# A change to a kernel

A Trainium2 kernel in raw Bass. Each change is traced through the code before it is run; then its result is given, and at the end why.

## The inputs

From the reference program:

~~~python
D_MODEL = 1024
BATCH = 1
SEQ = 512
DEPTH = 2
CHUNK = 64
N_META = 16
N_MIXERS = 2
D_FF = 4 * D_MODEL
EPS = 1e-6
M_HEADS = 8
M_DQK = D_MODEL // (2 * M_HEADS)
M_DV = D_MODEL // M_HEADS
M_QK = M_HEADS * M_DQK
M_V = M_HEADS * M_DV
M_IN = 2 * M_QK + 2 * M_V + 2 * M_HEADS
M_CHUNK = 64
A_HEADS = 8
A_DH = D_MODEL // (2 * A_HEADS)
A_DV = 2 * A_DH
Q_BLOCK = 128
SUBLN_EPS = 1e-5
N_MLSTM = (DEPTH + 1) // 2
N_DIFF = DEPTH // 2
kernel_name = "hybrid_mlstm_diffattn_stream_encoder"
_drawn_inputs = setup_inputs
def setup_inputs(seed: int = 0) -> dict:
    key = jax.random.key(seed)
    ks = jax.random.split(key, 16)
    nrm = jax.random.normal
    f32 = jnp.float32
    x = nrm(ks[0], (BATCH, SEQ, D_MODEL), f32)
    meta_tokens = nrm(ks[1], (N_META, D_MODEL), f32)
    norm_gains = 1.0 + 0.02 * nrm(ks[2], (DEPTH, 2, D_MODEL), f32)
    mlstm_w_in = nrm(ks[3], (N_MLSTM, D_MODEL, M_IN), f32) * D_MODEL ** -0.5
    ig_bias = 0.1 * nrm(ks[4], (N_MLSTM, M_HEADS), f32)
    fg_bias = jnp.linspace(3.0, 6.0, M_HEADS, dtype=f32)[None, :] + 0.1 * nrm(ks[5], (N_MLSTM, M_HEADS), f32)
    mlstm_b_gate = jnp.concatenate([ig_bias, fg_bias], axis=-1)
    mlstm_head_gain = 1.0 + 0.02 * nrm(ks[6], (N_MLSTM, M_V), f32)
    mlstm_w_out = nrm(ks[7], (N_MLSTM, M_V, D_MODEL), f32) * M_V ** -0.5
    diff_w_in = nrm(ks[8], (N_DIFF, D_MODEL, 3 * D_MODEL), f32) * D_MODEL ** -0.5
    diff_lambda = 0.1 * nrm(ks[9], (N_DIFF, 4, A_DH), f32)
    diff_head_gain = 1.0 + 0.02 * nrm(ks[10], (N_DIFF, A_HEADS * A_DV), f32)
    diff_w_out = nrm(ks[11], (N_DIFF, A_HEADS * A_DV, D_MODEL), f32) * (A_HEADS * A_DV) ** -0.5
    mlp_w_up = nrm(ks[12], (DEPTH, D_MODEL, D_FF), f32) * D_MODEL ** -0.5
    mlp_w_down = nrm(ks[13], (DEPTH, D_FF, D_MODEL), f32) * D_FF ** -0.5
    final_gain = 1.0 + 0.02 * nrm(ks[14], (D_MODEL,), f32)
    return {"x": x, "meta_tokens": meta_tokens, "norm_gains": norm_gains,
            "mlstm_w_in": mlstm_w_in, "mlstm_b_gate": mlstm_b_gate,
            "mlstm_head_gain": mlstm_head_gain, "mlstm_w_out": mlstm_w_out,
            "diff_w_in": diff_w_in, "diff_lambda": diff_lambda,
            "diff_head_gain": diff_head_gain, "diff_w_out": diff_w_out,
            "mlp_w_up": mlp_w_up, "mlp_w_down": mlp_w_down, "final_gain": final_gain}
def setup_inputs(seed=0):
    import zlib
    import numpy as np
    out = dict(_drawn_inputs(seed))
    spreads = {}
    factors = {'mlstm_head_gain': 5.08, 'diff_lambda': 8.0, 'diff_head_gain': 7.245, 'final_gain': 2.853}
    for name, (base, spread) in spreads.items():
        noise = np.random.default_rng([zlib.crc32(name.encode()), seed]).standard_normal(out[name].shape)
        drawn = base * np.exp(spread * noise) if base else spread * noise
        out[name] = __import__('jax').numpy.asarray(drawn.astype(out[name].dtype))
    for name, factor in factors.items():
        out[name] = (out[name] * factor).astype(out[name].dtype)
    return out
~~~

## The kernel

This version passes the check below. Parts that the changes do not touch are left out, as marked.

~~~python
from contextlib import ExitStack
import math
import concourse.bass as bass
from concourse import mybir
ALU = mybir.AluOpType
ACT = mybir.ActivationFunctionType
AX = mybir.AxisListType
F32 = mybir.dt.float32
F32R = mybir.dt.float32r
BF16 = mybir.dt.bfloat16
ds = bass.ds
P = 128
# ... lines 13 to 16 left out
HALF = T // 2
CB = D // P
FF = 4096
GROUPS = FF // D
HEADS = 8
# ... lines 22 to 38 left out
ALL = [(0, HALF), (HALF, HALF)]
SEQ = [(NMETA, X)]
B_SUM = 6
B_S0, B_ND = 2, 6
QSPLIT = 256
PIECES = [(0, 0, 256, B_S0, 0), (1, 128, 256, B_S0, 256),
# ... lines 45 to 47 left out
DCOL = [sum(q[2] - q[1] for q in PIECES[:n]) for n in range(len(PIECES) + 1)]
DW = DCOL[-1]
D_FULL = DCOL[-2]
# ... lines 51 to 57 left out
TILES0 = [(0, 128), (128, 128), (256, 128), (384, 128), (512, 16)]
TILES1 = [(16, 128), (144, 128), (272, 128), (400, 128), (0, 16)]
def wait(eng, sem, value):
    if not isinstance(value, int) or value > 0:
        eng.wait_ge(sem, value)
def heads_loop(eng, lead, step, tail=1):
    pairs = (HEADS - 1 - lead) // 2
    for h in range(-lead, 1):
        step(h, h % 2, h // 2)
    with eng.Fori(0, pairs) as i:
        step(i * 2 + 1, 1, i)
        step(i * 2 + 2, 0, i + 1)
    for h in range(2 * pairs + 1, HEADS + tail):
        step(h, h % 2, h // 2)
def exists(h):
    return not isinstance(h, int) or 0 <= h < HEADS
def program(nc, a, out):
    with ExitStack() as ctx:
# ... lines 76 to 86 left out
        def new(name, shape, dt=F32):
            return place(name, shape, dt, cursor, limit)
        h = new("h", [P, CB, T])
        y_at = cursor[0]
        yh = new("yh", [P, CB, T], F32R)
        yl = new("yl", [P, CB, T], F32R)
        y_end = a_at = cursor[0]
        ah = new("ah", [P, CB, T], F32R)
        al = new("al", [P, CB, T], F32R)
        a_end = cursor[0]
        wh = new("wh", [P, RING, CB, P], F32R)
        wl = new("wl", [P, RING, CB, P], F32R)
        raw = new("raw", [P, RAW, CB, 2 * P])
        tbuf = new("tbuf", [P, T])
        abuf = new("abuf", [P, T])
        acc = new("acc", [P, T])
        rb = new("rb", [P, T])
# ... lines 104 to 110 stand in the diff
        eps_s = new("eps_s", [P, 1])
        bias_i = new("bias_i", [HEADS, 1])
        bias_f = new("bias_f", [64, 1])
        stat = new("stat", [P, 2, 8])
        lam = new("lam", [P, 8])
        ucol = new("ucol", [P, 5, HEADS])
        neg_row = new("neg_row", [1, P], BF16)
        one_row = new("one_row", [1, 64], BF16)
# ... lines 119 to 125 left out
        qkf, vf0, nf = (place(n, [P, T], F32, w0, limit) for n in ("qkf", "vf0", "nf"))
        sqh, sql = (place(n, [P, T], F32R, w0, limit) for n in ("sqh", "sql"))
        dmat = place("dmat", [P, DW], F32, w0, limit)
        phi, plo = (place(n, [P, DW], F32R, w0, limit) for n in ("phi", "plo"))
# ... lines 130 to 133 left out
        ks, qhs, qls, vh, vl, of, mbc, nmbc = (
            [place(f"{name}{par}", shape, dt, w0, limit) for par in range(2)]
            for name, shape, dt in (("ks", [P, T], F32R), ("qhs", [P, T], F32R), ("qls", [P, T], F32R),
                                    ("vh", [P, 5, P], F32R), ("vl", [P, 5, P], F32R), ("of", [P, T], F32), ("mbc", [P, T], F32),
# ... lines 138 to 141 left out
        gi, gb, gu, gm, gnm = (place(n, [HEADS, T], F32, w0, a_end) for n in ("gi", "gb", "gu", "gm", "gnm"))
# ... lines 143 to 164 left out
        gate_rows = nc.dram_tensor("gate_rows", [2 * HEADS, T], F32).ap()
        def sem(name):
            return ctx.enter_context(nc.semaphore(name))
        def sems(names):
            return [sem(n) for n in names.split()]
        raw_in = [sem(f"raw_in{i}") for i in range(RAW)]
        mrow_in = [sem(f"mrow_in{i}") for i in range(2)]
        nrow_in = [sem(f"nrow_in{i}") for i in range(2)]
        small_in, gains_in, more_in, meta_come, lamv_in, m_sent, nm_sent, out_sent = sems("small_in gains_in more_in meta_come lamv_in m_sent nm_sent out_sent")
        ones_made, consts, ident_made, gain_t, gain_rd, gw_zero, gwh_done, gw_ready = sems(
            "ones_made consts ident_made gain_t gain_rd gw_zero gwh_done gw_ready")
        x_t, hx_rd, meta_t0, hm_rd = sems("x_t hx_rd meta_t0 hm_rd")
        split_hi, split_lo, unit_done, evac = sems("split_hi split_lo unit_done evac")
        h_ready, yh_done, y_ready, sq_done, acc_done, sum_done, ln_done, rb_ready = sems(
            "h_ready yh_done y_ready sq_done acc_done sum_done ln_done rb_ready")
        relu_done, sqa_done, ah_done, a_ready = sems("relu_done sqa_done ah_done a_ready")
# ... lines 181 to 188 stand in the diff
        lsig, w_done, hln_done, e_done, rs_rd, z_mul, zh_rd, z_ready = sems(
            "lsig w_done hln_done e_done rs_rd z_mul zh_rd z_ready")
        x_in = [sem(f"x_in{i}") for i in range(4)]
        unit_in = [sem(f"unit_in{i}") for i in range(3)]
        half_in = sem("half_in")
        qhi_done, qlo_done, khi_done, klo_done, v_t1, vt_rd1, meta_t, meta_rd = sems(
            "qhi_done qlo_done khi_done klo_done v_t1 vt_rd1 meta_t meta_rd")
        pv_done1, pv_rd1, ssq_done1, hln_done1, rs_rd1, z_mul1, zh_rd1 = sems(
# ... lines 197 to 200 left out
        rden_rd, e1_rd, attn_rd, at_t, at_rd = sems("rden_rd e1_rd attn_rd at_t at_rd")
        lam_dve, lam_act = sems("lam_dve lam_act")
        hg_done, fsum, fln, frs, fmul_act, fmul_dve = sems("hg_done fsum fln frs fmul_act fmul_dve")
# ... lines 204 to 206 left out
        def columns(w, c0, n):
            return w.rearrange("(k p) m -> p k m", p=P)[:, :, ds(c0, n)]
# ... lines 209 to 217 left out
        def _(sp):
# ... lines 219 to 224 left out
            sp.dma_start(bias_i[:, :], bg[0:HEADS, :]).then_inc(small_in, 16)
            sp.dma_start(bias_f[FG_ROW:FG_ROW + HEADS, :], bg[HEADS:2 * HEADS, :]).then_inc(small_in, 16)
            load_x(1)
            def load(slot, src, split=None):
                if split is not None:
                    sp.wait_ge(split_lo, split)
                sp.dma_start(raw[:, slot, :, :], src).then_inc(raw_in[slot], 16)
            def load_unit(slot, src, split):
                sp.wait_ge(split_lo, split)
# ... lines 234 to 237 left out
            def head0(h, split):
                for j in range(3):
                    if split is not None:
                        sp.wait_ge(split_lo, split + j)
# ... lines 242 to 258 left out
            def mlp(layer, base):
                up = a["mlp_w_up"][layer]
                down = a["mlp_w_down"][layer].rearrange("(g k p) m -> g p k m", k=CB, p=P)
                with sp.Fori(0, GROUPS) as g:
                    for j in range(4):
                        load(j % 2, columns(up, g * D + 256 * j, 256), g * 16 + (base + 2 * j - 2))
                    for j in range(4):
                        src = down[ds(g, 1), :, :, 256 * j:256 * j + 256].rearrange("g p k m -> p (g k) m")
                        load(j % 2, src, g * 16 + (base + 8 + 2 * j - 2))
            head0(0, None)
            with sp.Fori(1, HEADS) as i:
# ... lines 270 to 272 left out
            with sp.Fori(0, HEADS) as i:
# ... lines 274 to 283 left out
        def _(pool):
            nc.gpsimd.memset(ones, 1.0).then_inc(ones_made, 1)
            pool.wait_ge(ones_made, 1)
            nc.gpsimd.affine_select(out=ident[:, :], in_=ones, compare_op=ALU.is_equal, fill=0.0, base=0,
                                    pattern=[[-1, P]], channel_multiplier=1).then_inc(ident_made, 1)
            nc.gpsimd.memset(gwh[:, :, :].bitcast(F32), 0.0).then_inc(gw_zero, 1)
            nc.gpsimd.memset(gwl[:, :, :].bitcast(F32), 0.0).then_inc(gw_zero, 1)
            nc.gpsimd.memset(eps_d[:, :], EPS).then_inc(consts, 1)
            nc.gpsimd.memset(eps_s[:, :], SUBLN_EPS).then_inc(consts, 1)
            nc.gpsimd.memset(head_mean[:, :].bitcast(F32), 1.0 / P).then_inc(consts, 1)
# ... lines 294 to 308 stand in the diff
            pool.dma_start(gate_rows[HEADS:2 * HEADS, :], gnm[:, :]).then_inc(nm_sent, 16)
            pool.wait_ge(m_sent, 16)
            def m_row(n, p):
                pool.dma_start(mbc[p][:, :], gate_rows[ds(n, 1), :].broadcast_to([P, T])).then_inc(mrow_in[p], 16)
            def nm_row(n, p):
                pool.dma_start(nmbc[p][:, :], gate_rows[ds(n + HEADS, 1), :].broadcast_to([P, T])).then_inc(nrow_in[p], 16)
# ... lines 315 to 334 stand in the diff
                pool.wait_ge(sq_hi1, i + 1)
                nc.gpsimd.tensor_tensor(sql1[:, :], abuf[:, NMETA:T], sqh1[:, :].bitcast(F32),
                                        ALU.subtract).then_inc(sq_lo1, 1)
        @block.scalar
        def _(act):
            def copy(o, i, scale=1.0):
                return nc.scalar.activation(o, i, ACT.Copy, scale=scale)
            def split(u, k, layer):
                if isinstance(u, int) and u >= U_END:
                    return
                if k % 2 == 0:
                    missed = 16 * MISSED[layer][k // 2]
                    act.wait_ge(raw_in[k // 2], (u - k) * 4 + (16 - missed))
                wait(act, unit_done, u - RING + 1)
                copy(wh[:, k, :, :], raw[:, k // 2, :, P * (k % 2):P * (k % 2) + P]).then_inc(split_hi, 1)
            def split_unit(u, j, layer, head):
                act.wait_ge(unit_in[j], head * 16 + (CAME[layer][j] + 1) * 16)
                if layer == 0 and j == 0:
                    act.wait_ge(half_in, head * 16 + 16)
                wait(act, unit_done, u - 2)
                copy(wh[:, j, :, :], raw[:, j // 2, :, P * (j % 2):P * (j % 2) + P]).then_inc(split_hi, 1)
            def norm_prep(n, b, spans):
                t0 = spans[0][0]
                copy(yh[:, b, t0:T], h[:, b, t0:T], gains[:, 8 * n + b:8 * n + b + 1]).then_inc(yh_done, 1)
                wait(act, acc_done, 8 * n + b if n > 0 else b - 1)
                sq = tbuf if n == 0 and b % 2 else abuf
                nc.scalar.activation(sq[:, t0:T], h[:, b, t0:T], ACT.Square).then_inc(sq_done, 1)
            def norm_factor(n, spans, bank=B_SUM):
                act.wait_ge(sum_done, n + 1)
                src = ps[:, bank:bank + 2, 0:HALF] if len(spans) == 2 else ps[:, bank, 0:X]
                nc.scalar.activation(tokens(rb[:, :], spans), src, ACT.Ln, bias=eps_d[:, 0:1], scale=1.0 / D).then_inc(ln_done, 1)
                act.wait_ge(ln_done, n + 1)
                nc.scalar.activation(tokens(rb[:, :], spans), tokens(rb[:, :], spans), ACT.Exp, scale=-0.5).then_inc(rb_ready, 1)
# ... lines 368 to 370 left out
            for n, (name, first) in enumerate((("mlstm_head_gain", "l"), ("diff_head_gain", "l"), ("final_gain", ""))):
                src = a[name].rearrange("l (c p) -> (l c) p" if first else "(c p) -> c p", p=P)
# ... lines 373 to 377 left out
            for c in range(CB):
                act.wait_ge(hx_rd, c + 1)
                norm_prep(0, c, ALL)
                if c in (0, 2):
                    split_unit(c // 2, c // 2, 0, 0)
            split_unit(2, 2, 0, 0)
            norm_factor(0, ALL, 4)
            fg = slice(FG_ROW, FG_ROW + HEADS)
            act.wait_ge(gate_dve, 2)
            nc.scalar.activation(gabs[fg, :], gx[fg, :], ACT.Abs).then_inc(gate_act, 1)
            act.wait_ge(gate_act, 1)
# ... lines 389 to 399 stand in the diff
            def step0(hd, par, pair):
                n1, nxt = hd + 1, exists(hd + 1)
                first = isinstance(hd, int) and hd < 0
                if exists(hd):
                    wait(act, pv_done, hd)
                    for n, (c0, c1) in enumerate(P_CUTS):
# ... lines 406 to 411 stand in the diff
                if exists(hd):
                    act.wait_ge(evac, hd * 3 + 3)
                    wait(act, w_done, hd)
                    nc.scalar.activation(tbuf[:, :], of[par][:, :], ACT.Abs).then_inc(lsig, 1)
                    act.wait_ge(lsig, hd * 3 + 1)
                    nc.scalar.activation(tbuf[:, :], tbuf[:, :], ACT.Exp, scale=-1.0).then_inc(lsig, 1)
                    act.wait_ge(lsig, hd * 3 + 2)
                    nc.scalar.activation(tbuf[:, :], tbuf[:, :], ACT.Ln, bias=1.0).then_inc(lsig, 1)
                if nxt:
                    act.wait_ge(evac, n1 * 3 + 1)
                    wait(act, s_done, hd)
                    copy(ks[1 - par][0:64, :], qkf[64:128, :])
                    copy(qhs[1 - par][0:64, :], qkf[0:64, :])
                    copy(qhs[1 - par][64:128, :], qkf[0:64, :]).then_inc(stack_hi, 1)
                    if first:
                        act.wait_ge(u_t, 1)
# ... lines 428 to 437 stand in the diff
                    split(U_OUT0 + 3, 3, 0)
                if exists(hd):
                    act.wait_ge(pv_done, hd + 1)
                    wait(act, z_ready, hd)
                    wait(act, ssq_done, hd)
                    for b, t0, t1 in ((B_ND, 0, QSPLIT), (B_ND + 1, QSPLIT, T)):
                        copy(nf[:, t0:t1], ps[:, b, 0:t1 - t0], gains[:, ds(hd + 32, 1)])
                        last = nc.scalar.activation(abuf[:, t0:t1], ps[:, b, 0:t1 - t0], ACT.Square)
                    last.then_inc(num_rd, 1)
# ... lines 447 to 452 stand in the diff
                if exists(hd):
                    act.wait_ge(den_done, hd + 1)
                    nc.scalar.activation(acc[:, 0:QSPLIT], ps[:, B_ND, 0:QSPLIT], ACT.Square)
                    nc.scalar.activation(acc[:, QSPLIT:T], ps[:, B_ND + 1, 0:T - QSPLIT], ACT.Square).then_inc(den_sq, 1)
                    act.wait_ge(t_rd, hd + 1)
                    nc.scalar.activation(acc[:, :], acc[:, :], ACT.Ln).then_inc(hln_done, 1)
                    act.wait_ge(e_done, hd + 1)
                    nc.scalar.activation(acc[:, :], acc[:, :], ACT.Exp).then_inc(rs_rd, 1)
                if nxt:
                    act.wait_ge(v_t, n1 + 1)
                    wait(act, pv_done, hd)
                    copy(vh[1 - par][:, 0:4, :], ps[:, B_ND, :].rearrange("p (s e) -> p s e", e=P))
# ... lines 465 to 471 stand in the diff
                    copy(ah[:, ds(hd, 1), :].rearrange("p o t -> p (o t)"), nf[:, :]).then_inc(zh_rd, 1)
            heads_loop(act, 1, step0, tail=0)
            def out_product(layer, base, n, spans):
                for k in range(8):
                    if k < 6:
                        split(base + k + 4, k % 4, layer)
# ... lines 478 to 481 left out
            def up_units(layer, base, g_all, spans, factor=None):
                t0 = spans[0][0]
                for k in range(8):
                    split(base + (k + AHEAD), (k + AHEAD) % 4, layer)
# ... lines 486 to 490 left out
            def mlp(layer, base, spans):
                g0 = 4 * layer
                up_units(layer, base, g0, spans, factor=2 * layer + 1)
                for k in range(8):
                    split(base + 8 + k + AHEAD, (k + AHEAD) % 4, layer)
                with act.Fori(1, GROUPS - 1) as g:
                    up_units(layer, g * 16 + base, g + g0, spans)
                    for k in range(8):
                        split(g * 16 + (base + 8 + k + AHEAD), (k + AHEAD) % 4, layer)
                last = base + 16 * (GROUPS - 1)
                up_units(layer, last, g0 + GROUPS - 1, spans)
                for k in range(8):
                    if layer == 0 and k >= 8 - AHEAD:
                        split_unit(U_IN1 + k + AHEAD - 8, k + AHEAD - 8, 1, 0)
                    else:
                        split(last + 8 + k + AHEAD, (k + AHEAD) % 4, layer)
                    if layer == 0:
                        act.wait_ge(h_ready, base_h(2) + k + 1)
                        norm_prep(2, k, ALL)
                    else:
                        act.wait_ge(h_ready, base_h(4) + k + 1)
                        wait(act, acc_done, 32 + k)
# ... lines 513 to 516 left out
            nc.scalar.activation(lam[:, 2:4], lam[:, 0:2], ACT.Exp).then_inc(lam_act, 1)
# ... lines 518 to 520 left out
            def scores(n, i, c):
                act.wait_ge(max_done[c], n + 1)
                if c == 0:
                    wait(act, attn_rd, n - 1)
# ... lines 525 to 531 left out
            def turned(hd, n, i):
                act.wait_ge(at_t, n + 1)
                if i == 0:
                    wait(act, pv_done1, hd)
# ... lines 536 to 541 left out
            def step1(hd, par, pair):
# ... lines 543 to 563 left out
                if exists(hd - 1):
                    act.wait_ge(pv_done1, hd)
                    wait(act, z_ready, hd + (HEADS - 1))
# ... lines 567 to 572 left out
                if exists(n1):
                    act.wait_ge(evac, n1 * 3 + (U_IN1 + 1))
                    wait(act, sc_done[1], hd * 4)
# ... lines 576 to 596 left out
                if exists(hd - 1):
                    act.wait_ge(ssq_done1, hd)
                    nc.scalar.activation(acc[:, NMETA:T], ps[:, B_PV1, :], ACT.Ln, bias=eps_s[:, 0:1]).then_inc(hln_done1, 1)
                    act.wait_ge(hln_done1, hd)
                    nc.scalar.activation(acc[:, NMETA:T], acc[:, NMETA:T], ACT.Exp, scale=-0.5).then_inc(rs_rd1, 1)
                if exists(n1):
                    split_unit(n1 * 3 + (U_IN1 + 4), 1, 1, n1 + 1)
                if exists(hd - 1):
                    act.wait_ge(z_mul1, hd)
                    copy(ah[:, ds(hd - 1, 1), NMETA:T].rearrange("p o t -> p (o t)"), zf[:, :]).then_inc(zh_rd1, 1)
# ... lines 607 to 610 left out
            nc.scalar.activation(lam[:, 0:4], ps[:, 0, 0:4], ACT.Ln, bias=eps_d[:, 0:1], scale=1.0 / D).then_inc(fln, 1)
            act.wait_ge(fln, 1)
            nc.scalar.activation(lam[:, 0:4], lam[:, 0:4], ACT.Exp, scale=-0.5).then_inc(frs, 1)
# ... lines 614 to 618 left out
        def _(dve):
            V = nc.vector
            def split(u, k):
                if isinstance(u, int) and u >= U_END:
                    return
                dve.wait_ge(split_hi, u + 1)
                V.tensor_tensor(wl[:, k, :, :], raw[:, k // 2, :, P * (k % 2):P * (k % 2) + P],
                                wh[:, k, :, :].bitcast(F32), ALU.subtract).then_inc(split_lo, 1)
            def norm_prep(n, b, spans):
                t0 = spans[0][0]
                dve.wait_ge(yh_done, 8 * n + b + 1)
                V.scalar_tensor_tensor(yl[:, b, t0:T], h[:, b, t0:T], gains[:, 8 * n + b:8 * n + b + 1],
                                       yh[:, b, t0:T].bitcast(F32), ALU.mult, ALU.subtract).then_inc(y_ready, 1)
# ... lines 632 to 637 left out
            def scaled(u, k, spans, dest, src=None):
                dve.wait_ge(unit_done, u + 1)
                V.tensor_tensor(tokens(dest, spans), src or banks(k, spans), tokens(rb[:, :], spans), ALU.mult).then_inc(evac, 1)
# ... lines 641 to 649 left out
            V.tensor_copy(gwh[:, :, 0:HEADS], graw[:, :, 0:HEADS])
            V.tensor_copy(gwh[:, :, FG_ROW:FG_ROW + HEADS], graw[:, :, HEADS:2 * HEADS]).then_inc(gwh_done, 1)
            dve.wait_ge(gwh_done, 1)
            V.tensor_tensor(gwl[:, :, 0:HEADS], graw[:, :, 0:HEADS], gwh[:, :, 0:HEADS].bitcast(F32), ALU.subtract)
            V.tensor_tensor(gwl[:, :, FG_ROW:FG_ROW + HEADS], graw[:, :, HEADS:2 * HEADS],
                            gwh[:, :, FG_ROW:FG_ROW + HEADS].bitcast(F32), ALU.subtract).then_inc(gw_ready, 1)
            for c in range(CB):
                dve.wait_ge(yh_done, c + 1)
                V.scalar_tensor_tensor(yl[:, c, :], h[:, c, :], gains[:, c:c + 1], yh[:, c, :].bitcast(F32),
                                       ALU.mult, ALU.subtract).then_inc(y_ready, 1)
                if c in (1, 3):
                    split(c // 2, c // 2)
                if c + 2 < CB:
                    x_out(c + 2)
            ig, fg = slice(0, HEADS), slice(FG_ROW, FG_ROW + HEADS)
            split(2, 2)
            dve.wait_ge(rb_ready, 1)
            dve.wait_ge(gate_mm, 1)
            V.tensor_tensor(halves(gx[fg, :]), ps[fg, 6:8, 0:HALF], halves(rb[fg, :]), ALU.mult).then_inc(gate_dve, 1)
            dve.wait_ge(gate_dve, 1)
            V.tensor_scalar(gx[fg, :], gx[fg, :], bias_f[fg, 0:1], None, ALU.add).then_inc(gate_dve, 1)
            V.tensor_tensor(halves(gi[:, :]), ps[ig, 6:8, 0:HALF], halves(rb[ig, :]), ALU.mult).then_inc(gate_dve, 1)
            dve.wait_ge(gate_dve, 3)
            V.tensor_scalar(gi[:, :], gi[:, :], bias_i[:, 0:1], None, ALU.add).then_inc(gate_dve, 1)
# ... lines 674 to 680 stand in the diff
            dve.wait_ge(gate_dve, 7)
            V.tensor_tensor_scan(gm[:, :], gu[:, :], gu[:, :], 0.0, ALU.max, ALU.max).then_inc(gate_dve, 1)
            dve.wait_ge(gate_dve, 8)
            V.tensor_tensor(gnm[:, :], gb[:, :], gm[:, :], ALU.add).then_inc(gate_dve, 1)
            dve.wait_ge(gate_dve, 9)
# ... lines 686 to 699 stand in the diff
                wait(dve, den_done, hd)
                V.tensor_tensor(d[:, 128:256], dmat[:, 128:256], at(1), ALU.add)
                V.tensor_copy(d[:, 0:128], dmat[:, 0:128])
                V.tensor_tensor(d[:, 256:528], at(2), at(4), ALU.add).then_inc(dsum_first, 1)
                dve.wait_ge(dsum_first, hd * 3 + 1)
                V.tensor_tensor(d[:, 256:528], d[:, 256:528], at(5), ALU.add).then_inc(dsum_first, 1)
# ... lines 706 to 708 left out
                V.tensor_tensor(d[0:16, 512:528], d[0:16, 512:528], dmat[0:16, D_FULL:DW], ALU.add).then_inc(dsum_done, 1)
            def step0(hd, par, pair):
                n1, nxt = hd + 1, exists(hd + 1)
                first = isinstance(hd, int) and hd < 0
                if exists(hd):
                    dve.wait_ge(s_done, hd + 1)
                    dve.wait_ge(dready, hd + 1)
                    dm = dmat
                    for n, (b, w, c0) in enumerate(P_BANKS):
                        ins = V.scalar_tensor_tensor(dm[:, c0:c0 + w], ps[:, b, 0:w], SCORE_SCALE, dm[:, c0:c0 + w],
                                                     ALU.mult, ALU.mult)
                        if n in (1, 3):
                            ins.then_inc(p_done, 1)
                    V.scalar_tensor_tensor(dm[0:16, D_FULL:DW], ps[0:16, B_S0 + 3, 272:288], SCORE_SCALE,
                                           dm[0:16, D_FULL:DW], ALU.mult, ALU.mult).then_inc(p_done, 1)
                    wait(dve, pv_done, hd)
                    for n, (c0, c1) in enumerate(P_CUTS):
                        rows = 16 if c0 == D_FULL else P
                        dve.wait_ge(ph_done, hd * len(P_CUTS) + (n + 1))
                        last = V.tensor_tensor(plo[0:rows, c0:c1], dm[0:rows, c0:c1],
                                               phi[0:rows, c0:c1].bitcast(F32), ALU.subtract)
                    last.then_inc(p_ready, 1)
# ... lines 731 to 743 stand in the diff
                        scaled(2, 0, ALL, of[0][:, :], ps[:, 4:6, 0:HALF])
# ... lines 745 to 759 stand in the diff
                    split(U_OUT0 + 3, 3)
                if exists(hd):
                    dve.wait_ge(sq_hi, hd + 1)
                    V.tensor_tensor(sql[:, :], abuf[:, :], sqh[:, :].bitcast(F32), ALU.subtract).then_inc(sq_lo, 1)
                    dve.wait_ge(den_sq, hd + 1)
                    dve.wait_ge(emn_done, hd + 1)
# ... lines 766 to 768 left out
                    V.scalar_tensor_tensor(acc[:, 0:QSPLIT], acc[:, 0:QSPLIT], EPS, ps[:, B_ND, 0:QSPLIT],
                                           ALU.mult, ALU.add)
                    V.scalar_tensor_tensor(acc[:, QSPLIT:T], acc[:, QSPLIT:T], EPS, ps[:, B_ND + 1, 0:T - QSPLIT],
                                           ALU.mult, ALU.add).then_inc(t_rd, 1)
                    dve.wait_ge(hln_done, hd + 1)
                    dve.wait_ge(w_done, hd + 1)
                    V.scalar_tensor_tensor(acc[:, :], acc[:, :], -0.5, of[par][:, :], ALU.mult, ALU.add).then_inc(e_done, 1)
# ... lines 776 to 783 stand in the diff
                    V.tensor_tensor(nf[:, :], nf[:, :], acc[:, :], ALU.mult).then_inc(z_mul, 1)
                if nxt:
                    dve.wait_ge(vh_done, n1 + 1)
                    V.tensor_tensor(vl[1 - par][:, 0:4, :], ps[:, B_ND, :].rearrange("p (s e) -> p s e", e=P),
                                    vh[1 - par][:, 0:4, :].bitcast(F32), ALU.subtract)
                    V.tensor_tensor(vl[1 - par][0:16, 4, :], ps[0:16, B_ND + 1, 0:P],
                                    vh[1 - par][0:16, 4, :].bitcast(F32), ALU.subtract).then_inc(vl_done, 1)
                if exists(hd):
                    dve.wait_ge(zh_rd, hd + 1)
                    V.tensor_tensor(blk(al, hd), nf[:, :], blk(ah, hd).bitcast(F32), ALU.subtract).then_inc(z_ready, 1)
            heads_loop(dve, 1, step0, tail=0)
# ... lines 795 to 801 left out
            def out_product(base, n, spans):
                for k in range(8):
                    residual(base + k, k, k, spans, ready=n, src=ps[:, 2 * (k % 4):2 * (k % 4) + 2, 0:HALF] if n == 1 else None)
                    if k < 6:
                        split(base + k + 4, k % 4)
                    norm_prep(n, k, spans)
            def up_units(base, spans, g_all, factor=None):
                t0 = spans[0][0]
                for k in range(8):
                    split(base + (k + AHEAD), (k + AHEAD) % 4)
# ... lines 812 to 814 left out
                    V.scalar_tensor_tensor(tokens(tbuf[:, :], spans), banks(k, spans), 0.0, tokens(rb[:, :], spans),
                                           ALU.max, ALU.mult).then_inc(evac, 1)
# ... lines 817 to 819 left out
                    V.tensor_tensor(al[:, k, t0:T], abuf[:, t0:T], ah[:, k, t0:T].bitcast(F32), ALU.subtract).then_inc(a_ready, 1)
            def down_units(base, spans):
                for k in range(8):
                    split(base + (k + AHEAD), (k + AHEAD) % 4)
# ... lines 824 to 849 left out
            V.tensor_tensor(lamv[:, 2, :], lamv[:, 2, :], lamv[:, 3, :], ALU.mult).then_inc(lam_dve, 1)
# ... lines 851 to 853 left out
            V.scalar_tensor_tensor(lam[:, 4:5], lam[:, 3:4], -LAMBDA_INIT, lam[:, 2:3], ALU.add, ALU.subtract).then_inc(lam_dve, 1)
            V.tensor_scalar(gains[:, 40:48], gains[:, 40:48], 1.0 - LAMBDA_INIT, None, ALU.mult).then_inc(lam_dve, 1)
# ... lines 856 to 869 left out
            def weights(hd, n, i):
# ... lines 871 to 876 left out
                V.tensor_scalar(e[1][:, 0:w], e[1][:, 0:w], stat[:, i % 2, 5:6], lam[:, 4:5], ALU.mult, ALU.mult).then_inc(e1_rd, 1)
                dve.wait_ge(e1_rd, n + 1)
                wait(dve, at_t, n - 3)
                if i == 0:
                    wait(dve, meta_t, hd)
                V.scalar_tensor_tensor(attn[:, i, 0:w], e[0][:, 0:w], stat[:, i % 2, 4:5], e[1][:, 0:w],
                                       ALU.mult, ALU.add).then_inc(attn_rd, 1)
# ... lines 884 to 889 left out
            def step1(hd, par, pair):
# ... lines 891 to 926 left out
                if exists(hd - 1):
                    dve.wait_ge(rs_rd1, hd)
                    V.tensor_tensor(zf[:, :], zf[:, :], acc[:, NMETA:T], ALU.mult).then_inc(z_mul1, 1)
                if exists(n1):
                    wait(dve, v_t1, n1)
# ... lines 932 to 934 left out
                if exists(hd - 1):
                    dve.wait_ge(zh_rd1, hd)
                    V.tensor_tensor(blk(al, hd - 1)[:, NMETA:T], zf[:, :], blk(ah, hd - 1)[:, NMETA:T].bitcast(F32),
                                    ALU.subtract).then_inc(z_ready, 1)
            heads_loop(dve, 1, step1)
# ... lines 940 to 942 left out
            for i in range(4):
                dve.wait_ge(out_t[1], i + 1)
                V.tensor_scalar(fin[:, i, X:D], ps[:, OUT_BANKS[i][1], :], lam[:, i:i + 1], None, ALU.mult).then_inc(fmul_dve, 1)
        @block.tensor
        def _(pe):
            mm = nc.tensor.matmul
            def blocks(u, slot, mh, ml, spans, bank, free, kb0=0, kb1=CB, block_wait=None):
                if kb0 == 0:
                    pe.wait_ge(split_lo, u + 1)
                    wait(pe, evac, free)
                for kb in range(kb0, kb1):
                    if block_wait is not None:
                        block_wait(kb)
                    for n, (w, m) in enumerate(((wh, mh), (wh, ml), (wl, mh))):
                        for s, (t0, w_) in enumerate(spans):
                            last = mm(ps[:, bank + s, 0:w_], w[:, slot, kb, :], m[:, kb, t0:t0 + w_],
                                      start=(kb == 0 and n == 0), stop=(kb == CB - 1 and n == 2))
                if kb1 == CB:
                    last.then_inc(unit_done, 1)
            def unit(u, k, mh, ml, spans, block_wait=None):
                if len(spans) == 2:
                    blocks(u, k % 4, mh, ml, spans, 2 * (k % 2), u - 1, block_wait=block_wait)
                else:
                    blocks(u, k % 4, mh, ml, spans, k % 4, u - 3, block_wait=block_wait)
            def mean_squares(n, spans, bank=B_SUM):
                pe.wait_ge(acc_done, 8 * n + 8)
                for s, (t0, w) in enumerate(spans):
                    last = mm(ps[:, bank + s, 0:w], ones, acc[:, t0:t0 + w], start=True, stop=True)
                last.then_inc(sum_done, 1)
            def y_block(n):
                return lambda kb: pe.wait_ge(y_ready, 8 * n + kb + 1)
            def z_block(layer):
                return lambda kb: pe.wait_ge(z_ready, HEADS * layer + kb + 1)
            def part0(n1, j, kb0, kb1):
# ... lines 977 to 983 stand in the diff
                blocks(U_OUT0 + k, k, ah, al, ALL, 2 * k, U_OUT0, kb0, kb1, z_block(0))
            def weighted(par, passes, done):
                seen = set()
                for n, (j, t0, t1, _, _) in enumerate(PIECES):
                    rows = TILES0[j][1]
                    b, c = (B_ND, t0) if t1 <= QSPLIT else (B_ND + 1, t0 - QSPLIT)
                    for i, (what, lo) in enumerate(passes):
                        p = (plo if lo else phi)[0:rows, DCOL[n]:DCOL[n + 1]]
                        last = mm(ps[:, b, c:c + t1 - t0], what(rows, j), p, start=(b not in seen),
                                  stop=(n in (1, len(PIECES) - 1) and i == len(passes) - 1))
                        seen.add(b)
                last.then_inc(done, 1)
            def step0(hd, par, pair):
                n1, nxt = hd + 1, exists(hd + 1)
                first = isinstance(hd, int) and hd < 0
                if exists(hd):
                    pe.wait_ge(stack_lo, hd + 1)
# ... lines 1001 to 1006 stand in the diff
                            last = mm(ps[0:rows, b, c:c + t1 - t0], ks[par][:, s0:s0 + rows], q[:, t0:t1],
                                      start=(m == 0), stop=(m == 1))
                    last.then_inc(s_done, 1)
                if nxt and not first:
                    part0(n1, 0, 0, CB)
                elif not nxt:
                    out_part0(0, 0, 6)
                if exists(hd):
                    pe.wait_ge(p_ready, hd + 1)
                    pe.wait_ge(vl_done, hd + 1)
                    v_hi, v_lo = lambda rows, j: vh[par][0:rows, j, :], lambda rows, j: vl[par][0:rows, j, :]
                    weighted(par, ((v_hi, False), (v_hi, True), (v_lo, False)), pv_done)
                if nxt and not first:
                    part0(n1, 1, 0, CB)
                elif not nxt:
                    out_part0(1, 0, 4)
                if exists(hd):
                    pe.wait_ge(num_rd, hd + 1)
                    pe.wait_ge(dsl_done, hd + 1)
                    for b, t0, t1 in ((B_ND, 0, QSPLIT), (B_ND + 1, QSPLIT, T)):
                        for m, d in enumerate((dsh, dsl)):
                            last = mm(ps[:, b, 0:t1 - t0], ones_r[:, :], d[:, t0:t1], start=(m == 0), stop=(m == 1))
                    last.then_inc(den_done, 1)
                if nxt:
# ... lines 1031 to 1033 left out
                if exists(hd):
                    pe.wait_ge(den_sq, hd + 1)
                    pe.wait_ge(sq_lo, hd + 1)
                    for b, t0, t1 in ((B_ND, 0, QSPLIT), (B_ND + 1, QSPLIT, T)):
                        for m, sq in enumerate((sqh, sql)):
                            last = mm(ps[:, b, 0:t1 - t0], head_mean[:, :], sq[:, t0:t1], start=(m == 0), stop=(m == 1))
                    last.then_inc(ssq_done, 1)
                if nxt:
                    part0(n1, 2, 4, CB)
                if first:
                    pe.wait_ge(gate_dve, 7)
                    pe.wait_ge(rb_ready, 1)
                    for s, (t0, w) in enumerate(TILES0):
                        last = nc.tensor.transpose(ps[0:w, B_SUM, 8 * s:8 * s + 8], gu[:, t0:t0 + w],
                                                   ident[0:HEADS, 0:HEADS])
                    pe.wait_ge(more_in, 3 * 16)
                    nc.tensor.transpose(ps[:, B_SUM, 64:88], more_rows[:, :], ident[0:24, 0:24]).then_inc(u_t, 1)
                    pe.wait_ge(ucol_rd, 1)
                if nxt:
                    pe.wait_ge(evac, n1 * 3 + 2)
                    wait(pe, t_rd, n1)
# ... lines 1055 to 1057 left out
                    last.then_inc(v_t, 1)
            def turn_x(c):
                pe.wait_ge(x_in[c // 2], 16)
                wait(pe, hx_rd, c - 1)
# ... lines 1062 to 1099 left out
            pe.wait_ge(t_rd, HEADS)
# ... lines 1101 to 1116 left out
            def part(n1, j, kb0, kb1, block_wait=None):
                free = n1 * 3 + (U_IN1 + (-2, 0, 2)[j])
                first = isinstance(n1, int) and n1 == 0
                bank = B_Q1 if j == 0 else 0
                if first:
                    free, bank = (U_IN1 - 1, U_IN1 - 1, U_IN1)[j], (4, 0, 2)[j]
                blocks(n1 * 3 + (U_IN1 + j), j, yh, yl, SEQ if j == 0 else ALL, bank, free, kb0, kb1, block_wait)
            def scores(n, i, par):
                w = NMETA + P * (i + 1)
                cuts = [(0, w)] if i < 3 else ALL
                for c in range(2):
                    wait(pe, exp_done[c], n)
# ... lines 1129 to 1137 left out
            def turn(n, i):
                pe.wait_ge(attn_rd, n + 1)
                wait(pe, at_rd, n)
# ... lines 1141 to 1150 left out
            def turn_meta(n):
                pe.wait_ge(vt_rd1, min(n + 2, HEADS) if isinstance(n, int) else n + 2)
# ... lines 1153 to 1162 left out
            def out_part(k, kb0, kb1):
                if kb0 == 0 and k == 2:
                    pe.wait_ge(exp_done[0], 4 * HEADS)
                blocks(U_OUT1 + k, k, ah, al, SEQ, k, U_OUT1, kb0, kb1, z_block(1))
            def step1(hd, par, pair):
                n1, nxt = hd + 1, exists(hd + 1)
# ... lines 1169 to 1187 left out
                if exists(hd):
                    pe.wait_ge(evac, hd * 3 + (U_IN1 + 3))
                    wait(pe, at_rd, hd * 4)
                    wait(pe, hln_done1, hd - 1)
# ... lines 1192 to 1209 left out
                if exists(hd):
# ... lines 1211 to 1215 left out
                    wait(pe, meta_rd, hd)
                    wait(pe, vt_rd1, hd + 1)
# ... lines 1218 to 1261 left out
            for k in range(8):
                u = U_END - 8 + k
                blocks(u, k % 4, ah, al, SEQ, LAST_BANKS[k], u - 3 if k < 6 else u - 1, block_wait=
# ... lines 1265 to 1300 left out
~~~

## The check

Each version is built for the chip and then run in the instruction-level simulator with its race detector on. The run must end, and the outputs must be finite and agree with the reference within bounds. A version can fail by a data race, a semaphore race, a deadlock, NaN or inf, wrong values, a read of memory that it has not written, or a refusal by the build. The simulator fills memory that was never written with NaN and refuses most reads of bytes that still belong to an earlier tile.

## Change 1, to the kernel above

~~~diff
--- before.py
+++ after.py
@@ -104,7 +104,6 @@
         ident = new("ident", [P, P])
         ones_r = new("ones_r", [P, P], F32R)
         ones = ones_r[:, :].bitcast(F32)
-        causal = new("causal", [P, P])
         head_mean = new("head_mean", [P, P], F32R)
         gains = new("gains", [P, 56])
         eps_d = new("eps_d", [P, 1])
@@ -181,8 +180,8 @@
         gate_mm, gate_dve, gate_act, u_t, ucol_rd = sems("gate_mm gate_dve gate_act u_t ucol_rd")
         sq_hi, sq_lo, sq_hi1, sq_lo1 = sems("sq_hi sq_lo sq_hi1 sq_lo1")
         p_done, ph_done, vh_done, vl_done = sems("p_done ph_done vh_done vl_done")
-        stack_hi, stack_lo, v_t, dpre, dexp, dready, emn_done = sems(
-            "stack_hi stack_lo v_t dpre dexp dready emn_done")
+        stack_hi, stack_lo, v_t, dexp, dready, emn_done = sems(
+            "stack_hi stack_lo v_t dexp dready emn_done")
         s_done, p_ready, pv_done, den_done, num_rd, den_sq, x_rd, ssq_done, t_rd = sems(
             "s_done p_ready pv_done den_done num_rd den_sq x_rd ssq_done t_rd")
         dsum_first, dsum_done, dsh_done, dsl_done = sems("dsum_first dsum_done dsh_done dsl_done")
@@ -294,15 +293,17 @@
             nc.gpsimd.memset(one_row[:, :], 1.0).then_inc(consts, 1)
             nc.gpsimd.memset(neg_row[:, 0:64], NEG).then_inc(consts, 1)
             nc.gpsimd.memset(neg_row[:, 64:P], 0.0).then_inc(consts, 1)
-            nc.gpsimd.affine_select(out=causal[:, :], in_=ones, compare_op=ALU.is_ge, fill=0.0, base=0,
-                                    pattern=[[1, P]], channel_multiplier=-1).then_inc(consts, 1)
+            pool.wait_ge(consts, 6)
+            for par in range(2):
+                nc.gpsimd.memset(qls[par][64:128, :].bitcast(F32), 0.0).then_inc(consts, 1)
+            pool.wait_ge(consts, 8)
             for c in range(1, CB):
                 pool.wait_ge(sq_done, c + 1)
                 wait(pool, acc_done, c if c > 1 else 0)
                 nc.gpsimd.tensor_tensor(acc[:, :], abuf[:, :] if c == 1 else acc[:, :], (abuf, tbuf)[c % 2][:, :],
                                         ALU.add).then_inc(acc_done, 2 if c == 1 else 1)
             nc.gpsimd.memset(gone[:, :], 1.0).then_inc(consts, 1)
-            pool.wait_ge(consts, 8)
+            pool.wait_ge(consts, 9)
             pool.wait_ge(gate_dve, 8)
             pool.dma_start(gate_rows[0:HEADS, :], gm[:, :]).then_inc(m_sent, 16)
             pool.wait_ge(gate_dve, 10)
@@ -315,20 +316,22 @@
             def step0(hd, par, pair):
                 n1, n2 = hd + 1, hd + 2
                 if exists(n2):
-                    wait(pool, dpre, n1)
+                    wait(pool, dexp, n1)
                     m_row(n2, par)
                 if exists(n1):
                     pool.wait_ge(dexp, n1 + 1)
                     for c0, w in DIAG:
                         blk = dmat[0:w, c0:c0 + w]
-                        last = nc.gpsimd.tensor_tensor(blk, blk, causal[0:w, 0:w], ALU.mult)
+                        last = nc.gpsimd.affine_select(out=blk, in_=blk, compare_op=ALU.is_ge, fill=0.0, base=0,
+                                                       pattern=[[1, w]], channel_multiplier=-1)
                     last.then_inc(dready, 1)
                 if exists(n2):
                     if isinstance(hd, int) and n2 == 0:
                         pool.wait_ge(nm_sent, 16)
                     wait(pool, x_rd, n1)
                     nm_row(n2, par)
-            heads_loop(pool, 2, step0, tail=0)
+            for hd in range(-2, HEADS):
+                step0(hd, hd % 2, hd // 2)
             pool.wait_ge(z_ready, HEADS)
             pool.dma_start(lamv[:, :, :], a["diff_lambda"][0:1].broadcast_to([P, 4, DQK])).then_inc(lamv_in, 16)
             with pool.Fori(0, HEADS) as i:
@@ -389,11 +392,14 @@
             nc.scalar.activation(gexp[fg, :], gabs[fg, :], ACT.Exp, scale=-1.0).then_inc(gate_act, 1)
             act.wait_ge(gate_act, 2)
             nc.scalar.activation(gln[fg, :], gexp[fg, :], ACT.Ln, bias=1.0).then_inc(gate_act, 1)
-            def decays(n1, par):
-                act.wait_ge(dpre, n1 + 1)
-                d = dmat
-                nc.scalar.activation(d[:, 0:D_FULL], d[:, 0:D_FULL], ACT.Exp, scale=-1.0)
-                nc.scalar.activation(d[0:16, D_FULL:DW], d[0:16, D_FULL:DW], ACT.Exp, scale=-1.0).then_inc(dexp, 1)
+            def decays(n1, par, pair):
+                wait(act, dsum_done, n1)
+                act.wait_ge(mrow_in[1 - par], pair * 16 + 16 * (par + 1))
+                for n, (j, t0, t1, _, _) in enumerate(PIECES):
+                    rows = TILES0[j][1]
+                    last = nc.scalar.activation(dmat[0:rows, DCOL[n]:DCOL[n + 1]], mbc[1 - par][0:rows, t0:t1], ACT.Exp,
+                                                bias=ucol[0:rows, j, ds(n1, 1)], scale=-1.0)
+                last.then_inc(dexp, 1)
             def row(par, pair):
                 act.wait_ge(nrow_in[1 - par], pair * 16 + 16 * (par + 1))
                 nc.scalar.activation(nmbc[1 - par][:, :], nmbc[1 - par][:, :], ACT.Exp, scale=2.0).then_inc(emn_done, 1)
@@ -406,6 +412,8 @@
                         act.wait_ge(p_done, hd * len(P_CUTS) + (n + 1))
                         rows = 16 if c0 == D_FULL else P
                         copy(phi[0:rows, c0:c1], dmat[0:rows, c0:c1]).then_inc(ph_done, 1)
+                if nxt and not first:
+                    split_unit(n1 * 3 + 2, 2, 0, n1)
                 if exists(hd):
                     act.wait_ge(dsum_done, hd + 1)
                     copy(dsh[:, :], dsum[:, :]).then_inc(dsh_done, 1)
@@ -428,10 +436,6 @@
                         copy(ucol[:, 0:4, :], ps[:, B_SUM, 0:32].rearrange("p (s g) -> p s g", s=4))
                         copy(ucol[0:16, 4, :], ps[0:16, B_SUM, 32:40])
                         copy(gains[:, 32:56], ps[:, B_SUM, 64:88]).then_inc(ucol_rd, 1)
-                    else:
-                        decays(n1, par)
-                        split_unit(n1 * 3 + 2, 2, 0, n1)
-                    split_unit(n1 * 3 + 3, 0, 0, n1 + 1)
                 elif exists(hd):
                     act.wait_ge(unit_done, U_OUT0)
                     split(U_OUT0 + 2, 2, 0)
@@ -447,6 +451,9 @@
                     act.wait_ge(num_rd, hd + 1)
                     copy(sqh[:, :], abuf[:, :]).then_inc(sq_hi, 1)
                 if nxt:
+                    if not first:
+                        decays(n1, par, pair)
+                    split_unit(n1 * 3 + 3, 0, 0, n1 + 1)
                     if not first:
                         row(par, pair)
                         split_unit(n1 * 3 + 4, 1, 0, n1 + 1)
@@ -465,7 +472,8 @@
                     copy(vh[1 - par][0:16, 4, :], ps[0:16, B_ND + 1, 0:P]).then_inc(vh_done, 1)
                 if first:
                     split_unit(4, 1, 0, 1)
-                    decays(0, 1)
+                    act.wait_ge(ucol_rd, 1)
+                    decays(0, 1, -1)
                     row(1, -1)
                 if exists(hd):
                     act.wait_ge(z_mul, hd + 1)
@@ -674,7 +682,7 @@
             dve.wait_ge(gate_act, 3)
             V.scalar_tensor_tensor(glf[ig, :], gx[fg, :], 0.0, gln[fg, :], ALU.min, ALU.subtract).then_inc(gate_dve, 1)
             dve.wait_ge(gate_dve, 5)
-            dve.wait_ge(consts, 8)
+            dve.wait_ge(consts, 9)
             V.tensor_tensor_scan(gb[:, :], gone[ig, :], glf[ig, :], 0.0, ALU.mult, ALU.add).then_inc(gate_dve, 1)
             dve.wait_ge(gate_dve, 6)
             V.tensor_tensor(gu[:, :], gi[:, :], gb[:, :], ALU.subtract).then_inc(gate_dve, 1)
@@ -686,14 +694,6 @@
             V.tensor_scalar(gnm[:, :], gnm[:, :], -1.0, NM_MAX, ALU.mult, ALU.min).then_inc(gate_dve, 1)
             def blk(t, j):
                 return t[:, ds(j, 1), :].rearrange("p o t -> p (o t)")
-            def exponents(n1, par, pair):
-                wait(dve, p_ready, n1)
-                dve.wait_ge(mrow_in[1 - par], pair * 16 + 16 * (par + 1))
-                for n, (j, t0, t1, _, _) in enumerate(PIECES):
-                    rows = TILES0[j][1]
-                    last = V.tensor_scalar(dmat[0:rows, DCOL[n]:DCOL[n + 1]], mbc[1 - par][0:rows, t0:t1],
-                                           ucol[0:rows, j, ds(n1, 1)], 0.0, ALU.subtract, ALU.max)
-                last.then_inc(dpre, 1)
             def column_sums(hd):
                 d = dsum
                 at = lambda n: dmat[:, DCOL[n]:DCOL[n + 1]]
@@ -731,13 +731,12 @@
                     column_sums(hd)
                     if nxt:
                         scaled(n1 * 3, 0, ALL, qkf[:, :])
+                        split(n1 * 3 + 2, 2)
                     dve.wait_ge(dsh_done, hd + 1)
                     V.tensor_tensor(dsl[:, :], dsum[:, :], dsh[:, :].bitcast(F32), ALU.subtract).then_inc(dsl_done, 1)
                     dve.wait_ge(lsig, hd * 3 + 3)
                     V.scalar_tensor_tensor(of[par][:, :], of[par][:, :], 0.0, tbuf[:, :], ALU.min, ALU.subtract).then_inc(w_done, 1)
                 if nxt:
-                    if not first:
-                        exponents(n1, par, pair)
                     if first:
                         scaled(0, 0, ALL, qkf[:, :])
                         scaled(1, 1, ALL, vf0[:, :])
@@ -745,15 +744,12 @@
                     dve.wait_ge(stack_hi, n1 + 1)
                     q, k = qkf[0:64, :], qkf[64:128, :]
                     V.tensor_tensor(ks[1 - par][64:128, :], k, ks[1 - par][0:64, :].bitcast(F32), ALU.subtract)
-                    V.tensor_tensor(qls[1 - par][0:64, :], q, qhs[1 - par][0:64, :].bitcast(F32), ALU.subtract)
-                    V.tensor_tensor(qls[1 - par][64:128, :], q, qhs[1 - par][0:64, :].bitcast(F32),
+                    V.tensor_tensor(qls[1 - par][0:64, :], q, qhs[1 - par][0:64, :].bitcast(F32),
                                     ALU.subtract).then_inc(stack_lo, 1)
-                    if not first:
-                        split(n1 * 3 + 2, 2)
                     split(n1 * 3 + 3, 0)
                     if not first:
                         wait(dve, v_t, n1)
-                        scaled(n1 * 3 + 1, 0, ALL, vf0[:, :])
+                        scaled(n1 * 3 + 1, 1, ALL, vf0[:, :])
                         split(n1 * 3 + 4, 1)
                 elif exists(hd):
                     split(U_OUT0 + 2, 2)
@@ -776,8 +772,6 @@
                 if nxt and not first:
                     scaled(n1 * 3 + 2, 0, ALL, of[1 - par][:, :])
                 if first:
-                    dve.wait_ge(ucol_rd, 1)
-                    exponents(0, 1, -1)
                     split(4, 1)
                 if exists(hd):
                     dve.wait_ge(rs_rd, hd + 1)
@@ -977,7 +971,8 @@
                 first = isinstance(n1, int) and n1 == 0
                 if first and j == 2:
                     pe.wait_ge(ln_done, 1)
-                blocks(n1 * 3 + j, j, yh, yl, ALL, 2 * j if first else 0, 0 if first else n1 * 3 + j, kb0, kb1)
+                bank = 2 * j if first else B_S0 if j == 1 else 0
+                blocks(n1 * 3 + j, j, yh, yl, ALL, bank, 0 if first else n1 * 3 + min(j, 1), kb0, kb1)
             def out_part0(k, kb0, kb1):
                 if kb0 == 0 and k > 0:
                     pe.wait_ge(p_ready, HEADS)
@@ -1001,6 +996,7 @@
                     wait(pe, p_ready, hd)
                     if isinstance(hd, int) and hd == 0:
                         pe.wait_ge(evac, 3)
+                        pe.wait_ge(consts, 9)
                     for j, t0, t1, b, c in PIECES:
                         s0, rows = TILES0[j]
                         for m, q in enumerate((qhs[par], qls[par])):
~~~

### Trace

1. Hunks, in order.
 - `causal` tile (512 B per partition) removed; the later tiles move down.
 - Semaphore `dpre` removed.
 - GpSimd: the `causal` build goes; two memsets of `qls[par][64:128, :]` come in, with waits on `consts` 6 and 8; the final count becomes 9.
 - GpSimd `step0`: `m_row` waits on `dexp`; the mask becomes an in-place `affine_select`; the loop is unrolled over -2..7.
 - ScalarE `decays`: Exp straight from `mbc` with bias `ucol`, waiting on `dsum_done` and `mrow_in`.
 - ScalarE: `split_unit(n1*3+2)` moves up after the `phi` copies; `decays` and `split_unit(n1*3+3)` move after `sq_hi`; the first trip waits on `ucol_rd`.
 - VectorE: `consts` wait becomes 9; `exponents` goes; `split(n1*3+2, 2)` moves up; the second `qls` half goes; `scaled(n1*3+1)` takes k=1.
 - TensorE: `part0` j=1 goes to bank `B_S0` = 2, with free count `n1*3 + min(j, 1)`; head 0 waits `consts` 9.

2. `consts` count. The increments are eps_d, eps_s, head_mean, one_row and neg_row twice, which is 6. The `qls` memsets make 8 and `gone` makes 9. The old total was 6 + causal + gone = 8, so the printed waits of 9 fit. One engine makes all increments, and its waits at 6 and 8 separate them into groups, so reaching 9 needs every one. No printed wait on `consts` is left at the old total except GpSimd's own new one.

3. New bytes in `qls[64:128]`. The matmul reads all 128 partitions of `qls[par]`. VectorE now writes only 0:64; GpSimd writes 64:128 of both buffers over the full width. TensorE waits `consts` 9 at `hd == 0`, and `heads_loop` passes 0 as an int, so that branch is built before the first read. Nothing printed in layer 0 rewrites those rows. The memset through `.bitcast(F32)` has the form of the `head_mean` memset.

4. Do these early memsets hit a tile that start-up still uses? `qls` is placed with bound `limit`, the gate rows with bound `a_end`. The placement lines and the x staging addresses are left out. `gone` is filled only after the square loop. No printed line shows an overlap; this remains the unseen part.

5. Value of the scores. `ks` is [k_hi; k_lo], `qhs` is [q_hi; q_hi], `qls` is now [q_lo; 0]. The sum is k_hi q_hi + k_lo q_hi + k_hi q_lo. Only the low-by-low product is lost, a second-order residue.

6. Value of the decays. Before: exp(-max(m_t - u_s, 0)). Now: exp(-m_t + u_s), which is ScalarE's func(scale * in + bias) with scale -1, as the Trainium skill's ScalarE page gives it. For s ≤ t, m_t is the running maximum of u, so the clamp was idle. For s > t inside a diagonal block the exponent can be positive. Forget biases of 3 to 6 give roughly 0.1 or less per token, so about 10 over 128 tokens plus gate noise: far from overflow. The select then replaces those entries by 0, where `pattern=[[1, w]], channel_multiplier=-1` keeps t - s ≥ 0, the same shape as `causal`. VectorE multiplies only after `dready`. The values hold.

7. `dmat` reuse. `decays(n1)` overwrites what head hd used. Readers were ScalarE's `phi` copies, VectorE's `plo` subtraction and `column_sums`. The wait is `dsum_done` ≥ n1 = hd+1. `dsum_done` is incremented by the last `column_sums` instruction, after `plo` on VectorE's FIFO, and `plo` waited `ph_done`. TensorE reads `phi` and `plo`, not `dmat`. Every row that VectorE later reads is written: pieces below `D_FULL` have 128 rows, the last has 16.

8. `mbc` reuse. GpSimd at step hd waits `dexp` ≥ hd+1, so decays(hd), the last reader of `mbc[par]`, is done before `m_row(hd+2, par)`. Trips: hd=-2 and hd=-1 skip the wait; hd=0 waits 1; hd=6 and 7 issue no row. `mrow_in`: hd=-1 gives -16+32=16 on slot 0; hd=0 gives 16 on slot 1; hd=1 gives 32 on slot 0. The counts match the DMAs. The unrolled range equals the old `lead=2, tail=0` trips.

9. `ucol`. ScalarE itself copies it, and `act.wait_ge(ucol_rd, 1)` precedes `decays(0, 1, -1)`, so the same-engine read after write has its wait. The bias `ucol[0:rows, j, ds(n1, 1)]` is a per-partition [rows, 1] operand, legal there.

10. PSUM banks. Unit n1*3+1 now goes to banks 2 and 3, where head hd's scores lay. Does VectorE still read them? TensorE passes `pe.wait_ge(p_ready, hd + 1)` before `weighted`, hence before `part0(n1, 1, ...)`; the score reads precede `p_ready`. Next, head n1's scores overwrite bank 2: TensorE waited `evac` ≥ n1*3+2 for the v transposes at the end of step hd, so unit n1*3+1 has been evacuated. VectorE reads it by `scaled(n1*3+1, 1, ...)`, the k that the first trip uses for the unit in bank 2. Unit n1*3+2 in bank 0 waits `evac` ≥ n1*3+1, which is exactly unit n1*3 leaving bank 0. The next head's j=0 waits `evac` ≥ (n1+1)*3. The banks are closed.

11. Deadlock, middle trip hd=3, n1=4. ScalarE splits unit 14 after `phi`, needing `unit_done` 12, made in step 2. VectorE: `column_sums`, evacuate 12, split 14, dsl, w_done, stack_lo, then split 15, which needs `split_hi` 16. ScalarE reaches that after `stack_hi`, `pv_done` 4, `num_rd`, `sq_hi` and `decays(4)`. `pv_done` 4 needs `p_ready` 4 and `vl_done`, both already behind VectorE. `decays` needs row 4, issued by GpSimd in step 2 after `dexp` 3. Split 16 needs `row`: that `nm_row(4)` follows `dexp` 4, from ScalarE's step 2, and `x_rd` 3. `unit_done` 14 needs `evac` 13, already given. Then VectorE goes on to `sq_hi` and `den_sq`; the latter needs `dsl_done`, given. No cycle.

12. First and last trips. At hd=-1 VectorE's split(3) waits for ScalarE after `u_t`; TensorE gets there through `gate_dve` 7, `rb_ready` and `more_in`, none of them behind split(3). Split(4) follows `v_t` 1, which needs `evac` 2, done earlier on VectorE. At hd=7 the `elif` branches keep their order. The `split_hi` order (n1*3+2, +3, +4) is the same on both engines.

13. Removed waits. `exponents` took away `p_ready`, `mrow_in` and `ucol_rd` on VectorE; the later VectorE use of `dmat` has `dready`, which follows `dexp`. Nothing else printed relied on them.

14. Weighing. No fault was found in the printed lines. The riskiest new access is the scratch reuse of banks 2 and 3 by unit n1*3+1; `pe.wait_ge(p_ready, hd + 1)` and `pe.wait_ge(evac, n1 * 3 + 2)` close it. The early `qls` memset rests on unseen placement. The forecast is that the version should pass.

Verdict before the run: it passes the check (chance of passing: 80 in 100).

### Result

The version passed the check. It also gave the right result on a Trainium2 chip.

## Why change 1 passed

A near version failed with a data race:

~~~text
RaceCondition: Serialization hazard (Pool instruction with Q7 core 0 writing SBUF partitions 64-79 then Pool instruction with Q7 core 4 writing SBUF partitions 64-79): the earlier instruction is Pool instruction #17 and engine Pool is only synchronized with Pool instructions through #15 when the current instruction issues; two Q7 cores both reading, or both writing, the same 16 SBUF partitions at the same time can corrupt data and hang the Pool engine (seen on trn2 hardware). Make the Pool engine wait for the earlier instruction's completion before it issues the current one.
Earlier instruction:
[cut]
~~~

From that version to this one:

~~~diff
--- before.py
+++ after.py
@@ -297,4 +297,5 @@
             for par in range(2):
                 nc.gpsimd.memset(qls[par][64:128, :].bitcast(F32), 0.0).then_inc(consts, 1)
+            pool.wait_ge(consts, 8)
             for c in range(1, CB):
                 pool.wait_ge(sq_done, c + 1)
~~~

The place where it could most easily have broken is the pair of new memsets on `qls[par][64:128, :]`. They start at partition 64. In a Pool compute instruction the Q7 cores count from the operand's start partition, so core 0 writes partitions 64-79. The next Pool compute instruction, the `acc` addition over all partitions, starts at 0, so there core 4 writes 64-79. Program order does not order different cores. The bytes differ, but two cores writing the same 16 partitions together is the hazard.

`pool.wait_ge(consts, 8)` keeps it right: six earlier increments plus two memsets make 8, so both memsets have completed before the addition issues. `pool.wait_ge(consts, 6)` does the same on the other side, between the start-0 memsets such as `head_mean` and the first start-64 one.

The near version differs only in lacking the wait for 8. Its message names core 0 then core 4, both writing 64-79, with Pool synchronized through #15 and the earlier instruction #17. Instruction #17 is likely the second `qls` memset, the later one the first `acc` addition. The rule of two writers comes from the message; a skill page gives the related rule that consecutive Pool instructions are no barrier between Q7 cores.

The trace in hindsight. The step nearest the deciding lines is 2: it says the waits at 6 and 8 "separate them into groups", but uses that only to count to 9. It does not ask which Q7 core writes partitions 64-79, so the real risk went unexamined. Step 14 instead named the reuse of banks 2 and 3, whose closing lines hold. Recounted: 6 + 2 + 1 = 9; rows 16, 16, 32 for hd = -1, 0, 1. Step 4 rested on left-out placement lines; the pass settles that doubt for the check, and the right result on the chip agrees with it.

To carry over. When a change adds a GpSimd instruction whose operand starts at a partition other than 0, work out which Q7 core reads and which writes each 16-partition group in it and in the Pool instructions before and after it that no wait separates from it, and look for a completion wait or an explicit drain on both sides wherever two different cores both read, or both write, one group.
